# A change to a kernel

A Trainium2 kernel in Tile. Each change is traced through the code before it is run; then its result is given, and at the end why.

## The inputs

From the reference program:

~~~python
D_MODEL = 1024
BATCH = 1
SEQ = 1024
DEPTH = 2
DEC_BATCH = 8
DEC_SEQ = 8
PAST_LEN = 4096
PAGE_SIZE = 128
HEAD_DIM = 64
W_A = D_MODEL // 2
N_Q_HEADS = W_A // HEAD_DIM
N_KV_HEADS = 2
Q_PER_KV = N_Q_HEADS // N_KV_HEADS
W_KV = N_KV_HEADS * HEAD_DIM
WINDOW = 128
ROT_DIM = HEAD_DIM // 4
ROPE_THETA = 500000.0
MASK_VALUE = -1e30
CHUNK = 128
W_B = D_MODEL // 2
N_SG_GROUPS = 8
SG_GROUP_DIM = W_B // N_SG_GROUPS
W_C = D_MODEL // 2
HGRN_HEADS = 4
HGRN_DK = W_C // HGRN_HEADS
HGRN_CHUNK = 64
IN_SIZES = (W_A, W_KV, W_KV, W_A, W_B, W_B, W_B, W_C, W_C, W_C, W_C, D_MODEL, D_MODEL, D_MODEL)
IN_WIDTH = 2 * W_A + 2 * W_KV + 3 * W_B + 4 * W_C + 3 * D_MODEL
EPS = 1e-6
kernel_name = 'hybrid_swa_gmlp_hgrn2_step'
_drawn_inputs = setup_inputs
def setup_inputs(seed: int = 0) -> dict:
    key = jax.random.key(seed)
    ks = jax.random.split(key, 24)
    def nrm(k, shape, scale=1.0):
        return scale * jax.random.normal(k, shape, jnp.float32)
    return {
        'x_prompt': nrm(ks[0], (BATCH, SEQ, D_MODEL)),
        'x_sample': nrm(ks[1], (DEC_BATCH, DEC_SEQ, D_MODEL)),
        'cache_win_k': nrm(ks[2], (DEPTH, DEC_BATCH, WINDOW, N_KV_HEADS, HEAD_DIM)),
        'cache_win_v': nrm(ks[3], (DEPTH, DEC_BATCH, WINDOW, N_KV_HEADS, HEAD_DIM)),
        'state_hgrn': nrm(ks[4], (DEPTH, DEC_BATCH, HGRN_HEADS, HGRN_DK, HGRN_DK), 0.5),
        'c_prompt': nrm(ks[5], (BATCH, D_MODEL)),
        'c_sample': nrm(ks[6], (DEC_BATCH, D_MODEL)),
        'norm_g': 1.0 + nrm(ks[7], (DEPTH, D_MODEL), 0.05),
        'w_ada': nrm(ks[8], (DEPTH, D_MODEL, 3 * D_MODEL), D_MODEL ** -0.5),
        'b_ada': nrm(ks[9], (DEPTH, 3 * D_MODEL), 0.02),
        'w_in': nrm(ks[10], (DEPTH, D_MODEL, IN_WIDTH), D_MODEL ** -0.5),
        'q_norm_g': 1.0 + nrm(ks[11], (DEPTH, HEAD_DIM), 0.05),
        'k_norm_g': 1.0 + nrm(ks[12], (DEPTH, HEAD_DIM), 0.05),
        'sinks': nrm(ks[13], (DEPTH, N_Q_HEADS), 0.5),
        'sg_norm_g': 1.0 + nrm(ks[14], (DEPTH, W_B), 0.05),
        'w_spatial': nrm(ks[15], (DEPTH, N_SG_GROUPS, CHUNK, CHUNK), CHUNK ** -0.5),
        'b_spatial': 1.0 + nrm(ks[16], (DEPTH, N_SG_GROUPS, CHUNK), 0.02),
        'hgrn_lb': nrm(ks[17], (DEPTH, W_C)),
        'hgrn_norm_g': 1.0 + nrm(ks[18], (DEPTH, HGRN_DK), 0.05),
        'w_br_a': nrm(ks[19], (DEPTH, W_A, D_MODEL), W_A ** -0.5),
        'w_br_b': nrm(ks[20], (DEPTH, W_B, D_MODEL), W_B ** -0.5),
        'w_br_c': nrm(ks[21], (DEPTH, W_C, D_MODEL), W_C ** -0.5),
        'w_out': nrm(ks[22], (DEPTH, D_MODEL, D_MODEL), D_MODEL ** -0.5),
    }
def setup_inputs(seed=0):
    import zlib
    import numpy as np
    out = dict(_drawn_inputs(seed))
    spreads = {}
    factors = {'q_norm_g': 22.261, 'sinks': 47.445, 'b_spatial': 5.354, 'hgrn_norm_g': 3.147}
    for name, (base, spread) in spreads.items():
        noise = np.random.default_rng([zlib.crc32(name.encode()), seed]).standard_normal(out[name].shape)
        drawn = base * np.exp(spread * noise) if base else spread * noise
        out[name] = __import__('jax').numpy.asarray(drawn.astype(out[name].dtype))
    for name, factor in factors.items():
        out[name] = (out[name] * factor).astype(out[name].dtype)
    return out
~~~

## The kernel

This version passes the check below. Parts that the changes do not touch are left out, as marked.

~~~python
import math
import numpy as np
import concourse.bacc as bacc
import concourse.bass as bass
import concourse.tile as tile
from concourse import mybir
from concourse.bass_utils import run_bass_kernel_spmd
F32 = mybir.dt.float32
F32R = mybir.dt.float32r
I32 = mybir.dt.int32
U8 = mybir.dt.uint8
AF = mybir.ActivationFunctionType
ALU = mybir.AluOpType
AX = mybir.AxisListType
D = 1024
SEQ = 1024
NB = 8
TS = 8
NTOK = SEQ + NB * TS
EPS = 1e-6
NEG = -1e30
TINY = float(np.finfo(np.float32).tiny)
CH = [(0, 384), (384, 384), (768, 320)]
TT = [(i * 128, 128) for i in range(8)] + [(1024, 64)]
LEV = [1, 2, 4, 8, 16, 32, 64]
MLEV = [1, 2, 4, 8, 16]
def _columns():
    q, k, v, ga, ub, vb, gb, qc, fc, ic, gc, ma, mb, mc = np.cumsum(
        [0, 512, 128, 128, 512, 512, 512, 512, 512, 512, 512, 512, 1024, 1024])
# ... lines 30 to 51 stand in the diff
    c["mask_p"] = np.concatenate([prev, cur], 1).astype(f)
    ms = np.full((128, 2, 192), NEG, f)
# ... lines 54 to 77 left out
def _layout(x):
    f = np.float32
    a = {k: np.asarray(v) for k, v in x.items()}
    L = a["w_in"].shape[0]
    o = {}
    xt = np.concatenate([a["x_prompt"][0], a["x_sample"].reshape(NB * TS, D)], 0)
    o["xT"] = xt.T.reshape(8, 128, NTOK)
# ... lines 85 to 94 stand in the diff
    o["norm_g"] = a["norm_g"].reshape(L, 8, 128).transpose(0, 2, 1)
    o["qkg"] = np.broadcast_to(np.stack([a["q_norm_g"], a["k_norm_g"]], 1)[:, None], (L, 128, 2, 64))
    o["sink_p"] = np.broadcast_to(a["sinks"][:, None], (L, 128, 8))
# ... lines 98 to 115 left out
    for k, v in _consts().items():
        o["c_" + k] = np.ascontiguousarray(v)
    return o, L
# ... lines 119 to 130 stand in the diff
    dp = tc.alloc_tile_pool(name="dram", bufs=1, space=bass.MemoryType.DRAM)
    V, S, G, T = nc.vector, nc.scalar, nc.gpsimd, nc.tensor
    cnt = [0]
    def uid(s):
# ... lines 135 to 140 stand in the diff
    def bank(n="ps"):
        return px.tile([128, 512], F32, tag="aux", name=uid(n))
    def mbank():
        return pm.tile([128, 512], F32, tag="mm", name=uid("mm"))
    def v3(ap, b):
        return ap.rearrange("p (a b) -> p a b", b=b)
    def bc_in(ap, n):
        s = list(ap.shape)
        return ap.unsqueeze(len(s)).to_broadcast(s + [n])
    def bc_mid(ap, n):
        s = list(ap.shape)
        return ap.unsqueeze(1).to_broadcast([s[0], n] + s[1:])
    def cst(name, shape, dt=F32):
        t = cp.tile(shape, dt, tag="c_" + name, name="c_" + name)
# ... lines 155 to 165 stand in the diff
    V.tensor_mul(cT[:, :, 0:9], ctr, cts)
    mask_p = cst("mask_p", [128, 256])
    mask_h = cp.tile([128, len(MLEV), 64], U8, tag="mask_h", name="mask_h")
    mh = slab("mh")
    nc.sync.dma_start(v3(mh[:, 0:len(MLEV) * 64], 64), i["c_mask_h"])
# ... lines 171 to 187 stand in the diff
            V.scalar_tensor_tensor(y, a[:, :w], 1.5, y, ALU.add, ALU.mult)
    lbt = cp.tile([128, L, 4], F32, tag="lbt", name="lbt")
    oml = cp.tile([128, L, 4], F32, tag="oml", name="oml")
    def lower_bounds():
        raw = sm.tile([128, L, 4], F32, tag="lbr", name="lbr", bufs=1)
# ... lines 193 to 203 left out
        V.tensor_mul(raw, raw, bc_mid(mx, L))
        V.tensor_copy(lbt[:, 0], raw[:, 0])
        for l in range(1, L):
# ... lines 207 to 235 stand in the diff
        b = cp.tile([128, 24], F32, tag=f"bada{l}", name=f"bada{l}")
        nc.sync.dma_start(b, i["b_ada"][l])
        bada.append(b)
# ... lines 239 to 241 left out
    side = []
    def pump(n=1):
        for _ in range(n):
            for g in list(side):
                try:
                    next(g)
                except StopIteration:
                    side.remove(g)
    def drain(*gens):
        for g in gens:
            if g in side:
                side.remove(g)
            for _ in g:
                pass
    def prep(parts):
# ... lines 257 to 266 stand in the diff
        for m in range(0, MT_G, 2):
            units.append([(i["w_in"][l, m], 8, 0), (i["w_in"][l, m + 1], 8, 128)])
# ... lines 269 to 278 stand in the diff
            nxt[0] += 1
    def unit():
        w = ready.pop(0)
        return w
    class Main:
        first = False
# ... lines 285 to 289 left out
    M = Main()
    def f_mtile(w, off, kk, rhs, evac, npump=1):
        wh, wl = w
        for c, (t0, n) in enumerate(CH):
            ps = mbank()
            for k in range(kk):
                rh, rl = rhs(c, k)
                a, b = wh[:, k, off:off + 128], wl[:, k, off:off + 128]
                T.matmul(ps[:, 0:n], a, rh, start=k == 0, stop=False)
                T.matmul(ps[:, 0:n], b, rh, start=False, stop=False)
# ... lines 300 to 383 stand in the diff
        pss = bank("lvs")
        tot8 = None
        for a, m in enumerate(LEV):
# ... lines 387 to 417 left out
            av = A[:, 0:1024].rearrange("p (b two m) -> p b two m", two=2, m=m)
# ... lines 419 to 432 left out
        for u0 in (0, 4, 8):
# ... lines 434 to 443 left out
        for u0 in (0, 4):
# ... lines 445 to 448 left out
            for u in range(u0, u0 + 4):
# ... lines 450 to 452 left out
                else:
                    V.scalar_tensor_tensor(SA[:, u * 128:u * 128 + 128], SA[:, u * 128 - 128:u * 128],
# ... lines 455 to 461 stand in the diff
        og = slab("og")
        G.memset(og[64:128, 1024:1152], 0.0)
        junk = small("hj", 128, bufs=1)
        for u0 in (0, 4):
            po = bank("po")
            for u in range(u0, u0 + 4):
                d = po[:, (u - u0) * 128:(u - u0) * 128 + 128]
                if u > 0:
                    T.matmul(d, Q[:, u * 128:u * 128 + 128], SA[:, u * 128 - 128:u * 128], start=True, stop=False)
                T.matmul(d, A[:, u * 128:u * 128 + 128], v[:, u * 128:u * 128 + 128], start=u == 0, stop=True)
            for u in range(u0, u0 + 4):
# ... lines 473 to 478 stand in the diff
        T.matmul(po[0:64, 0:128], A[0:64, 1024:1088], v[0:64, 1024:1152], start=False, stop=True)
        S.activation(junk[0:64], po[0:64, 0:128], AF.Square, accum_out=ss[0:64, 8:9])
        V.tensor_mul(og[0:64, 1024:1152], po[0:64, 0:128], gcs[0:64, 1024:1152])
# ... lines 482 to 491 left out
        vv = small("hv", 9)
        V.tensor_scalar(vv, ss, 1.0 / 128, EPS, ALU.mult, ALU.add)
        rs = small("hr", 9)
# ... lines 495 to 498 left out
        for u0 in (0, 4, 8):
            pk = bank("yt")
            if u0 < 8:
                for u in range(4):
                    T.transpose(pk[:, u * 128:u * 128 + 128], og[:, (u0 + u) * 128:(u0 + u) * 128 + 128], ident)
                S.mul(yc[:, u0 * 128:u0 * 128 + 512], pk, hg)
            else:
                T.transpose(pk[:, 0:64], og[0:64, 1024:1152], ident[0:64, 0:64])
# ... lines 507 to 534 stand in the diff
        V.tensor_max(mx[:, 0:n], mx[:, 0:n], sink)
        V.tensor_scalar_mul(nm[:, 0:n], mx[:, 0:n], -1.0)
        es = small("ses", 8)
# ... lines 538 to 542 left out
        V.tensor_add(rsum[:, 0:n], rsum[:, 0:n], es[:, 0:n])
        V.reciprocal(rsum[:, 0:n], rsum[:, 0:n])
# ... lines 545 to 551 stand in the diff
        nc.gpsimd.dma_start(o["wvp"][l], v[:, 896:1024])
        nc.gpsimd.dma_start(o["wvs"][l, :, 120:128, :], v[0:64, 1024:1152])
        nc.gpsimd.dma_start(o["wvs"][l, :, 0:120, :], i["cv"][l, :, 8:128, :])
        KS = [[slab("ks", F32R) for _ in range(2)] for _ in range(2)]
        for n0 in (0, 4):
# ... lines 557 to 560 left out
            for a in range(2):
                p = pk[64 * a:64 * a + 64, :]
                hi, lo = KS[a]
# ... lines 564 to 567 left out
                yield
        kn = small("kn", 64, bufs=1)
        pk = bank("pkn")
# ... lines 571 to 583 stand in the diff
                S.copy(QS[0:64, a * 512:a * 512 + 512], p)
                V.tensor_sub(QS[64:128, a * 512:a * 512 + 512], p, QS[0:64, a * 512:a * 512 + 512].bitcast(F32))
            yield
            w = 256 if n else 128
            k0 = (n - 1) * 128 if n else 0
# ... lines 589 to 608 left out
            nh = 2 if n else 1
            for a in range(2):
                for hb in range(nh):
                    pt = bank("pt")
# ... lines 613 to 632 left out
                                    yst[:, 0:1024].rearrange("p (g t) -> p g t", g=4))
# ... lines 634 to 640 stand in the diff
        ck, cv = slab("ck"), slab("cv")
        nc.sync.dma_start(qt[:, 256:640], i["c_mask_s"].rearrange("p a b -> p (a b)"))
        mask_s = v3(qt[:, 256:640], 192)
# ... lines 644 to 666 left out
        pt, pn = bank("pts"), bank("ptn")
# ... lines 668 to 689 left out
    def vb_norm(l, VB, ss):
        V.tensor_add(ss[:, 0:9], ss[:, 0:9], ss[:, 9:18])
        V.tensor_scalar(ss[:, 0:9], ss[:, 0:9], 1.0 / 512, EPS, ALU.mult, ALU.add)
        rs = small("brs", 9)
        rsqrt(ss[:, 0:9], rs, 9)
        yield
        for j in range(4):
            for t, (t0, r) in enumerate(TT):
                d = VB[j][0:r, t * 128:t * 128 + 128]
                V.scalar_tensor_tensor(d, d, rs[0:r, t:t + 1], sgg[l][0:r, j * 128:j * 128 + 128], ALU.mult, ALU.mult)
            nc.gpsimd.dma_start(o["sgv"][l, :, j * 128:j * 128 + 128], VB[j][0:64, 1024:1152])
            yield
    def b_consts(l):
        a, b = slab("ws"), slab("ws2")
        ws[l], wss[l], sgg[l] = v3(a[:, 0:1024], 128), v3(b[0:64, 0:512], 64), b[:, 512:1024]
# ... lines 705 to 710 stand in the diff
        for g in gs:
            j, hf = g // 2, (g % 2) * 64
            pz = bank("pz")
            vv = v3(VB[j], 128)[:, :, hf:hf + 64]
# ... lines 715 to 734 left out
    qkg, qg8, sinkp, sinks, sgg, ws, wss, bsp, bsps = ({} for _ in range(9))
    def layer_consts(l):
        def ld(d, name, shape, src):
            t = cp.tile(shape, F32, tag=name, name=uid(name))
            nc.sync.dma_start(t, src)
            d[l] = t
        ld(qkg, "qkg", [128, 2, 64], i["qkg"][l])
        ld(sinkp, "sink_p", [128, 8], i["sink_p"][l])
        ld(sinks, "sink_s", [128, 4], i["sink_s"][l])
        ld(bsp, "bs", [128, 8], i["bs"][l])
        ld(bsps, "bs_s", [64, 8], i["bs_s"][l])
        t = cp.tile([128, 64], F32, tag="qg8", name=uid("qg8"))
        V.tensor_scalar_mul(t, qkg[l][:, 0, :], 0.125)
        qg8[l] = t
# ... lines 749 to 777 stand in the diff
                S.activation(f[:, t0:t0 + n], ps, AF.Sigmoid)
            def ev_q(c, t0, n, ps):
# ... lines 780 to 824 stand in the diff
        for u2 in range(2):
            s = [slab("vb"), slab("vb")]
            VB += s
            def ev_vb(t, r, ps):
                S.copy(s[0][0:r, t * 128:t * 128 + 128], ps[:, 0:128])
# ... lines 830 to 843 stand in the diff
            def ev_gb(t, r, ps):
                sg = small("gs", 256)
                S.activation(sg[0:r], ps, AF.Sigmoid)
                V.tensor_mul(sg[0:r], sg[0:r], ps)
# ... lines 848 to 854 stand in the diff
            yh, yl = [], []
            def load_y(src, gate):
                for kk in range(4):
                    y = slab("yr")
                    nc.sync.dma_start(y[:, 0:NTOK], src[kk])
                    if gate is not None:
                        g = slab("gr")
                        nc.sync.dma_start(g[:, 0:NTOK], gate[kk])
                        G.tensor_mul(y[:, 0:NTOK], y[:, 0:NTOK], g[:, 0:NTOK])
                    a, c = slab("yh", F32R), slab("yl", F32R)
                    split(a[:, 0:NTOK], c[:, 0:NTOK], y[:, 0:NTOK])
# ... lines 866 to 873 stand in the diff
            for j in range(8):
                w = unit()
                M.first = True
                sg = slab("sg")
                def ev_s(c, t0, n, ps):
                    S.activation(sg[:, t0:t0 + n], ps, AF.Sigmoid)
                f_mtile(w, 0, 8, rhs_h, ev_s)
                if j == 0:
                    drain(ly)
# ... lines 883 to 890 left out
                f_mtile(w, 128, 4, rhs_y, ev_m)
        drain(*side)
        Hm = new_H()
# ... lines 894 to 931 stand in the diff
    nc = bacc.Bacc("TRN2", target_bir_lowering=False, num_devices=1)
    ins = {k: nc.dram_tensor("in_" + k, a.shape, mybir.dt.from_np(a.dtype), kind="ExternalInput").ap()
# ... lines 934 to 944 stand in the diff
    yp = np.ascontiguousarray(y[:SEQ]).reshape(1, SEQ, D)
    ys = np.ascontiguousarray(y[SEQ:]).reshape(NB, TS, D)
# ... lines 947 to 949 left out
~~~

## The check

Each version is built for the chip and then run in the instruction-level simulator with its race detector on. The run must end, and the outputs must be finite and agree with the reference within bounds. A version can fail by a data race, a semaphore race, a deadlock, NaN or inf, wrong values, a read of memory that it has not written, or a refusal by the build. The simulator fills memory that was never written with NaN and refuses most reads of bytes that still belong to an earlier tile. Tile gives a tile its slot at its first write; tiles of one tag take their slots in the order in which the code first writes them, while other ready work may be reordered; a deadlock over slots is found when the kernel is built. The race detector takes semaphore waits and drains, with what follows from them, as order. Queue order serves between TensorE's matmuls and transposes, except in the row-tile case below; on another engine it does not order a compute instruction's write after an earlier compute instruction's read, whatever the distance. It also counts as data races, when nothing orders them, two engines on one PSUM bank and 32-partition quadrant, reads included; two matmuls from different row tiles of one tiling mode into one bank and quadrant; and two Pool instructions in which different Q7 cores both read or both write the same 16 partitions, the cores being counted from each operand's start partition. A wait on an engine's compute instruction covers its earlier compute instructions. Most reads of SBUF or PSUM bytes last written under another tensor's name are refused, padding included.

## Change 1, to the kernel above

~~~diff
--- before.py
+++ after.py
@@ -30,22 +30,23 @@
     r = np.arange(128)
     pair = lambda o, g: np.concatenate([o + g * 64 + np.arange(64), o + (4 + g) * 64 + np.arange(64)])
     t = []
-    for h in range(4):
-        t += [fc + h * 128 + r, qc + h * 128 + r, ic + h * 128 + r, gc + h * 128 + r]
     t += [pair(ga, g) for g in range(4)]
     t += [k + r, v + r]
     t += [pair(q, g) for g in range(4)]
+    for h in range(4):
+        t += [fc + h * 128 + r, qc + h * 128 + r, ic + h * 128 + r, gc + h * 128 + r]
     for o in (vb, ub, gb):
         t += [o + j * 128 + r for j in range(4)]
-    for o in (mc, ma, mb):
+    for o in (ma, mc, mb):
         t += [o + j * 128 + r for j in range(8)]
     return t
 COLS = _columns()
-MT_C, MT_GA, MT_KV, MT_Q, MT_VB, MT_UB, MT_GB, MT_G = 0, 16, 20, 22, 26, 30, 34, 38
+MT_GA, MT_KV, MT_Q, MT_C, MT_VB, MT_UB, MT_GB, MT_G = 0, 4, 6, 10, 26, 30, 34, 38
 def _consts():
     f = np.float32
     c = {}
     c["ident"] = np.eye(128, dtype=f)
+    c["sel"] = np.ascontiguousarray(np.tile(np.eye(32, dtype=f), (4, 1))[:, :10])
     i = np.arange(128)
     cur = np.where(i[None, :] <= i[:, None], f(0), f(NEG))
     prev = np.where(i[None, :] > i[:, None], f(0), f(NEG))
@@ -85,10 +86,10 @@
     w = a["w_in"][:, :, np.concatenate(COLS)].reshape(L, 8, 128, len(COLS), 128)
     o["w_in"] = w.transpose(0, 3, 2, 1, 4)
     perm = np.concatenate(COLS[MT_GA:MT_GA + 4]) - COLS[MT_GA][0]
-    wb = np.stack([a["w_br_c"], a["w_br_a"][:, perm], a["w_br_b"]], 1)
+    wb = np.stack([a["w_br_a"][:, perm], a["w_br_c"], a["w_br_b"]], 1)
     o["w_br"] = wb.reshape(L, 3, 4, 128, 8, 128).transpose(0, 1, 4, 3, 2, 5)
     o["w_out"] = a["w_out"].reshape(L, 8, 128, 8, 128).transpose(0, 3, 2, 1, 4)
-    o["w_ada"] = a["w_ada"].reshape(L, 8, 128, 3, 1024).transpose(0, 3, 1, 2, 4)
+    o["w_ada"] = a["w_ada"].reshape(L, 8, 128, 24, 128).transpose(0, 3, 2, 1, 4)
     c = np.concatenate([a["c_prompt"], a["c_sample"]], 0)
     o["cT"] = c.T.reshape(8, 128, 9).transpose(1, 0, 2)
     o["b_ada"] = a["b_ada"].reshape(L, 24, 128).transpose(0, 2, 1)
@@ -119,12 +120,14 @@
 def _outputs(L):
     return dict(yT=(8, 128, NTOK), wkp=(L, 128, 128), wvp=(L, 128, 128), hp=(L, 4, 128, 128),
                 wks=(L, NB, 128, 128), wvs=(L, NB, 128, 128), hs=(L, NB, 4, 128, 128), sgv=(L, 64, 512))
+NSLAB = 18
+SLABNAMES = set()
 def build(tc, i, o, L):
     nc = tc.nc
     cp = tc.alloc_tile_pool(name="const", bufs=1)
     hp = tc.alloc_tile_pool(name="h", bufs=1)
     wp = tc.alloc_tile_pool(name="w", bufs=2)
-    sp = tc.alloc_tile_pool(name="slab", bufs=18)
+    sp = tc.alloc_tile_pool(name="slab", bufs=NSLAB)
     sm = tc.alloc_tile_pool(name="small", bufs=2)
     pm = tc.alloc_tile_pool(name="pmm", bufs=4, space=bass.MemoryType.PSUM)
     px = tc.alloc_tile_pool(name="paux", bufs=4, space=bass.MemoryType.PSUM)
@@ -135,6 +138,7 @@
         cnt[0] += 1
         return f"{s}_{cnt[0]}"
     def slab(n="s", dt=F32):
+        SLABNAMES.add(n)
         return sp.tile([128, 1152], dt, tag="slab", name=uid(n))
     def small(n, w, dt=F32, bufs=2):
         return sm.tile([128, w], dt, tag=n, name=uid(n), bufs=bufs)
@@ -155,11 +159,12 @@
         nc.sync.dma_start(t, i["c_" + name])
         return t
     ident = cst("ident", [128, 128])
+    sel = cst("sel", [128, 10])
     ones = cp.tile([128, 128], F32, tag="ones", name="ones")
     V.memset(ones, 1.0)
     cT = cp.tile([128, 8, 32], F32, tag="cT", name="cT")
-    ctr = sm.tile([128, 8, 9], F32, tag="ctr", name="ctr", bufs=1)
-    cts = sm.tile([128, 8, 9], F32, tag="cts", name="cts", bufs=1)
+    ctr = v3(slab("ctr")[:, 0:72], 9)
+    cts = v3(slab("cts")[:, 0:72], 9)
     nc.sync.dma_start(ctr, i["cT"])
     G.memset(cT, 0.0)
     S.activation(cts, ctr, AF.Sigmoid)
@@ -171,17 +176,13 @@
     V.tensor_copy(mask_h, v3(mh[:, 0:len(MLEV) * 64], 64))
     cos = cst("cos", [128, 9, 8])
     sin = cst("sin", [128, 9, 8])
-    tril = cst("tril", [128, 128])
-    trilb = cst("trilb", [64, 64])
     blk = cst("blk", [64, 8])
-    qb_s = cp.tile([128, 8, 64], F32, tag="qb_s", name="qb_s")
-    G.memset(qb_s, 0.0)
     def rsqrt(v, out, w):
-        y = out
-        it = small("rs_i", w, I32)
+        y, r = out, out.shape[0]
+        it = small("rs_i", 18, I32)[0:r]
         V.tensor_scalar(it[:, :w], v.bitcast(I32), 1, None, ALU.arith_shift_right)
         V.tensor_scalar(y.bitcast(I32), it[:, :w], -1, 0x5F3759DF, ALU.mult, ALU.add)
-        a = small("rs_a", w)
+        a = small("rs_a", 18)[0:r]
         for _ in range(3):
             V.tensor_mul(a[:, :w], y, y)
             V.scalar_tensor_tensor(a[:, :w], a[:, :w], -0.5, v, ALU.mult, ALU.mult)
@@ -207,29 +208,32 @@
             V.tensor_add(lbt[:, l], lbt[:, l - 1], raw[:, l])
         V.tensor_sub(lbt, lbt, bc_mid(raw[:, 0], L))
         V.tensor_scalar(oml, lbt, -1.0, 1.0, ALU.mult, ALU.add)
-    def ada(l, adaT, adaA, rounds):
-        for r in rounds:
+    def ada(l, kts):
+        adaT = ada_t[l]
+        for p in range(0, len(kts), 2):
             ps = bank("ada")
-            for k in range(8):
+            for a in range(2):
                 wa = slab("wa")
-                nc.sync.dma_start(wa[:, 0:1024], i["w_ada"][l, r, k])
-                for c in range(4):
-                    T.matmul(ps[32 * c:32 * c + 32, 0:256], cT[:, k, :], wa[:, c * 256:c * 256 + 256],
-                             start=k == 0, stop=k == 7, tile_position=(0, 32 * c))
-                yield
+                nc.sync.dma_start(v3(wa[:, 0:1024], 128), i["w_ada"][l, kts[p + a]])
+                for e in range(2):
+                    for c in range(4):
+                        k = 2 * c + e
+                        T.matmul(ps[32 * c:32 * c + 32, a * 128:a * 128 + 128], cT[:, k, :],
+                                 wa[:, k * 128:k * 128 + 128], start=e == 0, stop=e == 1, tile_position=(0, 32 * c))
             sb = slab("adas")
             S.copy(sb[:, 0:256], ps[:, 0:256])
             yield
             pt = bank("adat")
-            for hf in range(2):
-                T.transpose(pt[:, hf * 128:hf * 128 + 128], sb[:, hf * 128:hf * 128 + 128], ident)
-            av = adaT[:, r * 8:r * 8 + 8, :].rearrange("p (c h) n -> p c h n", h=2)
-            bv = bada[l][:, r * 8:r * 8 + 8].rearrange("p (c h) -> p c h", h=2)
-            for hf in range(2):
-                V.tensor_add(av[:, :, hf, :], v3(pt[:, hf * 128:hf * 128 + 128], 32)[:, :, 0:9],
-                             bc_in(bv[:, :, hf], 9))
-            if r == 1:
-                V.scalar_tensor_tensor(adaA, adaT[:, 8:16, :], 1.0, bc_in(gnorm[l][:, :], 9), ALU.add, ALU.mult)
+            for a in range(2):
+                T.matmul(pt[:, a * 16:a * 16 + 10], sb[:, a * 128:a * 128 + 128], sel, start=True, stop=True)
+            for a in range(2):
+                kt = kts[p + a]
+                d, b = adaT[:, kt, :], bada[l][:, kt:kt + 1]
+                if 8 <= kt < 16:
+                    V.tensor_scalar(d, pt[:, a * 16:a * 16 + 9], b, 1.0, ALU.add, ALU.add)
+                    V.tensor_scalar_mul(d, d, gnorm[l][:, kt - 8:kt - 7])
+                else:
+                    V.tensor_scalar_add(d, pt[:, a * 16:a * 16 + 9], b)
             yield
     bada, gnorm = [], []
     for l in range(L):
@@ -257,10 +261,12 @@
         wh = wp.tile([128, 8, 256], F32R, tag="wh", name=uid("wh"))
         wl = wp.tile([128, 8, 256], F32R, tag="wl", name=uid("wl"))
         for ap, kk, off in parts:
-            raw = wp.tile([128, 8, 128], F32, tag="wr", name=uid("wr"), bufs=2)
-            nc.sync.dma_start(raw[:, 0:kk], ap)
-            S.copy(wh[:, 0:kk, off:off + 128], raw[:, 0:kk])
-            V.tensor_sub(wl[:, 0:kk, off:off + 128], raw[:, 0:kk], wh[:, 0:kk, off:off + 128].bitcast(F32))
+            for k0 in range(0, kk, 4):
+                raw = wp.tile([128, 4, 128], F32, tag="wr", name=uid("wr"), bufs=3)
+                nc.sync.dma_start(raw, ap[:, k0:k0 + 4])
+                hi = wh[:, k0:k0 + 4, off:off + 128]
+                S.copy(hi, raw)
+                V.tensor_sub(wl[:, k0:k0 + 4, off:off + 128], raw, hi.bitcast(F32))
         return wh, wl
     units = []
     for l in range(L):
@@ -269,10 +275,11 @@
         for b in range(3):
             for j in range(8):
                 units.append([(i["w_in"][l, MT_G + 8 * b + j], 8, 0), (i["w_br"][l, b, j], 4, 128)])
-        for j in range(0, 8, 2):
+        for j in range(0, 4, 2):
             units.append([(i["w_out"][l, j], 8, 0), (i["w_out"][l, j + 1], 8, 128)])
     ready = []
     nxt = [0]
+    NPC = 2
     def prefetch():
         if nxt[0] < len(units):
             ready.append(prep(units[nxt[0]]))
@@ -300,84 +307,102 @@
                 T.matmul(ps[:, 0:n], a, rl, start=False, stop=k == kk - 1)
             evac(c, t0, n, ps[:, 0:n])
             M.group_end(npump)
-    def t_unit(H, evac, npump=1):
+    def t_unit(H, Hs, evac, npump=1):
         wh, wl = unit()
         M.first = True
         for t, (t0, r) in enumerate(TT):
             c, off = t // 3, (t % 3) * 128
             ps = mbank()
-            for k in range(8):
-                a, b = H[c][:, 0, k, off:off + r], H[c][:, 1, k, off:off + r]
-                T.matmul(ps[0:r, 0:256], a, wh[:, k, :], start=k == 0, stop=False)
-                T.matmul(ps[0:r, 0:256], a, wl[:, k, :], start=False, stop=False)
-                T.matmul(ps[0:r, 0:256], b, wh[:, k, :], start=False, stop=k == 7)
-            evac(t, r, ps[0:r, 0:256])
+            if r == 128:
+                for k in range(8):
+                    a, b = H[c][:, 0, k, off:off + r], H[c][:, 1, k, off:off + r]
+                    T.matmul(ps[:, 0:256], a, wh[:, k, :], start=k == 0, stop=False)
+                    T.matmul(ps[:, 0:256], a, wl[:, k, :], start=False, stop=False)
+                    T.matmul(ps[:, 0:256], b, wh[:, k, :], start=False, stop=k == 7)
+                evac(t, r, ps[:, 0:256])
+            else:
+                for k in range(8):
+                    a = Hs[:, k, :]
+                    T.matmul(ps[:, 0:256], a, wh[:, k, :], start=k == 0, stop=False)
+                    T.matmul(ps[:, 0:256], a, wl[:, k, :], start=False, stop=k == 7)
+                tm = small("gs", 256)
+                S.copy(tm[0:64], ps[64:128, 0:256])
+                V.tensor_add(tm[0:64], tm[0:64], ps[0:64, 0:256])
+                evac(t, r, tm[0:64])
             M.group_end(npump)
+    def sample_h(H2):
+        hs = hp.tile([128, 8, 128], F32R, tag="Hs", name=uid("Hs"))
+        S.copy(hs[:, :, 0:64], H2[:, 0, :, 256:320].bitcast(F32))
+        S.copy(hs[:, :, 64:128], H2[:, 1, :, 256:320].bitcast(F32))
+        return hs
     def split(dst_h, dst_l, src):
         S.copy(dst_h, src)
         V.tensor_sub(dst_l, src, dst_h.bitcast(F32))
     def new_H():
         return [hp.tile([128, 2, 8, n], F32R, tag=f"H{c}", name=uid("H")) for c, (t0, n) in enumerate(CH)]
-    def pre_norm(X, ssq, adaT, adaA):
+    def chunk(n="u"):
+        return slab(n)
+    def rstd_bc(c, ssq):
+        t0, n = CH[c]
+        tl = [(a, min(128, n - a)) for a in range(0, n, 128)]
         ps = bank("ss")
-        for t, (t0, r) in enumerate(TT):
-            T.matmul(ps[0:r, t:t + 1], ssq[:, t0:t0 + r], ones[:, 0:1], start=True, stop=True)
-        vv = small("nv", 9)
-        V.memset(vv[:, 8:9], 1.0)
-        V.tensor_scalar(vv[:, 0:8], ps[:, 0:8], 1.0 / D, EPS, ALU.mult, ALU.add)
-        V.tensor_scalar(vv[0:64, 8:9], ps[0:64, 8:9], 1.0 / D, EPS, ALU.mult, ALU.add)
-        rs = small("nr", 9)
-        rsqrt(vv, rs, 9)
-        dg = slab("dg")
-        for t, (t0, r) in enumerate(TT):
-            V.tensor_scalar_mul(dg[0:r, t0:t0 + r], ident[0:r, 0:r], rs[0:r, t:t + 1])
-        H = new_H()
-        for c, (t0, n) in enumerate(CH):
-            pb = bank("rb")
-            if c < 2:
-                T.matmul(pb[:, 0:n], ones, dg[:, t0:t0 + n], start=True, stop=True)
-            else:
-                T.matmul(pb[:, 0:256], ones, dg[:, t0:t0 + 256], start=True, stop=True)
-                T.matmul(pb[:, 256:320], ones[0:64, :], dg[0:64, 1024:1088], start=True, stop=True)
-            npr = min(n, SEQ - t0)
-            for k in range(8):
-                u = slab("nu")
-                V.tensor_mul(u[:, 0:n], X[k][:, t0:t0 + n], pb[:, 0:n])
-                V.tensor_scalar(u[:, 0:npr], u[:, 0:npr], adaA[:, k, 0:1], adaT[:, k, 0:1], ALU.mult, ALU.add)
-                if npr < n:
-                    us = v3(u[:, npr:n], TS)
-                    V.tensor_mul(us, us, bc_in(adaA[:, k, 1:9], TS))
-                    V.tensor_add(us, us, bc_in(adaT[:, k, 1:9], TS))
-                split(H[c][:, 0, k, :], H[c][:, 1, k, :], u[:, 0:n])
-        return H
-    def sumsq(X, k, ssq):
-        if k == 0:
-            S.activation(ssq[:, 0:NTOK], X[:, 0:NTOK], AF.Square)
-        else:
-            q = slab("sq")
-            S.activation(q[:, 0:NTOK], X[:, 0:NTOK], AF.Square)
-            V.tensor_add(ssq[:, 0:NTOK], ssq[:, 0:NTOK], q[:, 0:NTOK])
+        for t, (a, r) in enumerate(tl):
+            T.matmul(ps[0:r, t:t + 1], ssq[:, a:a + r], ones[:, 0:1], start=True, stop=True)
+        vv = small("nv", 3)
+        V.memset(vv, 1.0)
+        nf = n // 128
+        V.tensor_scalar(vv[:, 0:nf], ps[:, 0:nf], 1.0 / D, EPS, ALU.mult, ALU.add)
+        if nf < 3:
+            V.tensor_scalar(vv[0:64, 2:3], ps[0:64, 2:3], 1.0 / D, EPS, ALU.mult, ALU.add)
+        rs = small("nr", 3)
+        rsqrt(vv, rs, 3)
+        dg = chunk()
+        for t, (a, r) in enumerate(tl):
+            V.tensor_scalar_mul(dg[0:r, a:a + r], ident[0:r, 0:r], rs[0:r, t:t + 1])
+        pb = bank("rb")
+        nn = nf * 128
+        T.matmul(pb[:, 0:nn], ones, dg[:, 0:nn], start=True, stop=True)
+        if nn < n:
+            T.matmul(pb[:, nn:n], ones[0:64, :], dg[0:64, nn:n], start=True, stop=True)
+        return pb
+    def modulate(l, k, u, t0, n):
+        npr = max(0, min(n, SEQ - t0))
+        adaT = ada_t[l]
+        if npr:
+            V.tensor_scalar(u[:, 0:npr], u[:, 0:npr], adaT[:, 8 + k, 0:1], adaT[:, k, 0:1], ALU.mult, ALU.add)
+        if npr < n:
+            us = v3(u[:, npr:n], TS)
+            V.tensor_mul(us, us, bc_in(adaT[:, 8 + k, 1:9], TS))
+            V.tensor_add(us, us, bc_in(adaT[:, k, 1:9], TS))
+    def norm_chunk(l, c, X, ssq, Hc):
+        t0, n = CH[c]
+        pb = rstd_bc(c, ssq)
+        yield
+        for k in range(8):
+            u = chunk()
+            V.tensor_mul(u[:, 0:n], X[k], pb[:, 0:n])
+            modulate(l, k, u, t0, n)
+            split(Hc[:, 0, k, :], Hc[:, 1, k, :], u[:, 0:n])
+            if k % 2:
+                yield
     def hgrn(l, h, f, q, v, gcs, spill):
         V.tensor_scalar(f[:, 0:NTOK], f[:, 0:NTOK], oml[:, l, h:h + 1], lbt[:, l, h:h + 1], ALU.mult, ALU.add)
         V.tensor_scalar_max(f[:, 0:NTOK], f[:, 0:NTOK], TINY)
         K = slab("hk")
         V.tensor_scalar(K[:, 0:NTOK], f[:, 0:NTOK], -1.0, 1.0, ALU.mult, ALU.add)
-        e = slab("he")
+        Q = slab("hq")
+        V.tensor_mul(Q[:, 0:NTOK], q[:, 0:NTOK], f[:, 0:NTOK])
+        e = q
         G.tensor_mul(e[:, 0:NTOK], q[:, 0:NTOK], K[:, 0:NTOK])
-        Q = q
-        V.tensor_mul(Q[:, 0:NTOK], Q[:, 0:NTOK], f[:, 0:NTOK])
-        s0 = slab("s0")
-        nc.sync.dma_start(v3(s0[:, 0:1024], 128), i["s0"][l, h])
-        yield
-        pd = bank("dg")
-        for t, (t0, r) in enumerate(TT):
-            T.matmul(pd[0:r, t:t + 1], e[:, t0:t0 + r], ones[:, 0:1], start=True, stop=True)
-        dg = small("hd", 9)
-        V.tensor_copy(dg[:, 0:8], pd[:, 0:8])
-        V.tensor_copy(dg[0:64, 8:9], pd[0:64, 8:9])
+        yield
         A = slab("ha")
-        G.tensor_mul(v3(A[:, 0:1024], 128), bc_mid(ident, 8), bc_in(dg[:, 0:8], 128))
-        G.tensor_scalar_mul(A[0:64, 1024:1088], ident[0:64, 0:64], dg[0:64, 8:9])
+        for u0 in (0, 4):
+            pd = bank("dg")
+            T.matmul(pd, ones, e[:, u0 * 128:u0 * 128 + 512], start=True, stop=True)
+            V.tensor_mul(v3(A[:, u0 * 128:u0 * 128 + 512], 128), v3(pd, 128), bc_mid(ident, 4))
+        pd = bank("dgs")
+        T.matmul(pd[:, 0:64], ones, e[:, 1024:1088], start=True, stop=True)
+        V.tensor_mul(A[0:64, 1024:1088], pd[0:64, 0:64], ident[0:64, 0:64])
         tt = slab("ht")
         tot = f[:, 0:NTOK]
         off = 0
@@ -455,7 +480,10 @@
                                            tot[:, u:u + 1], d, ALU.mult, ALU.add)
             yield
         nc.gpsimd.dma_start(o["hp"][l, h], SA[:, 896:1024])
-        qd = qb_s.rearrange("p b (c t) -> p (b c) t", t=TS)
+        qb = slab("qb")
+        G.memset(qb[:, 0:512], 0.0)
+        qb_s = v3(qb[:, 0:512], 64)
+        qd = v3(qb[:, 0:512], TS)
         V.tensor_copy(qd[:, 0:64:9, :], v3(Q[:, 1024:1088], TS))
         ss = small("hss", 9)
         V.memset(ss[:, 8:9], 1.0)
@@ -473,6 +501,8 @@
                 S.activation(junk, po[:, (u - u0) * 128:(u - u0) * 128 + 128], AF.Square, accum_out=ss[:, u:u + 1])
             V.tensor_mul(og[:, u0 * 128:u0 * 128 + 512], po, gcs[:, u0 * 128:u0 * 128 + 512])
             yield
+        s0 = slab("s0")
+        nc.sync.dma_start(v3(s0[:, 0:1024], 128), i["s0"][l, h])
         po = bank("pos")
         for b in range(8):
             T.matmul(po[0:64, 0:128], qb_s[:, b, :], s0[:, b * 128:b * 128 + 128], start=b == 0, stop=False)
@@ -507,28 +537,30 @@
                 S.mul(yc[:, 1024:1088], pk[:, 0:64], hg)
             yield
         nc.gpsimd.dma_start(spill[h], yc[:, 0:NTOK])
-    def norm_rope(s, g):
+    def norm_rope(s, r, t, nt, nh, g):
+        w, m = nt * nh * 64, nt * nh
+        s = s[0:r, 0:w]
         sq = slab("rq")
-        S.activation(sq, s, AF.Square)
+        S.activation(sq[0:r, 0:w], s, AF.Square)
         ss = small("rss", 18)
-        V.tensor_reduce(ss, v3(sq, 64), AX.X, ALU.add)
-        V.tensor_scalar(ss, ss, 1.0 / 64, EPS, ALU.mult, ALU.add)
+        V.tensor_reduce(ss[0:r, 0:m], v3(sq[0:r, 0:w], 64), AX.X, ALU.add)
+        V.tensor_scalar(ss[0:r, 0:m], ss[0:r, 0:m], 1.0 / 64, EPS, ALU.mult, ALU.add)
         rs = small("rrs", 18)
-        rsqrt(ss, rs, 18)
-        V.tensor_mul(v3(s, 64), v3(s, 64), bc_in(rs, 64))
-        G.tensor_mul(v3(s, 64), v3(s, 64), bc_mid(g, 18))
-        yield
-        s4 = s.rearrange("p (a h d) -> p a h d", h=2, d=64)
+        rsqrt(ss[0:r, 0:m], rs[0:r, 0:m], m)
+        V.tensor_mul(v3(s, 64), v3(s, 64), bc_in(rs[0:r, 0:m], 64))
+        G.tensor_mul(v3(s, 64), v3(s, 64), bc_mid(g[0:r], m))
+        yield
+        s4 = s.rearrange("p (a h d) -> p a h d", h=nh, d=64)
         x1, x2 = s4[:, :, :, 0:8], s4[:, :, :, 8:16]
-        cb = cos.unsqueeze(2).to_broadcast([128, 9, 2, 8])
-        sb = sin.unsqueeze(2).to_broadcast([128, 9, 2, 8])
-        t = [sq[:, j * 144:j * 144 + 144].rearrange("p (a h d) -> p a h d", h=2, d=8) for j in range(4)]
-        V.tensor_mul(t[0], x1, cb)
-        V.tensor_mul(t[1], x2, sb)
-        V.tensor_mul(t[2], x1, sb)
-        V.tensor_mul(t[3], x2, cb)
-        V.tensor_sub(x1, t[0], t[1])
-        V.tensor_add(x2, t[2], t[3])
+        cb = cos[0:r, t:t + nt].unsqueeze(2).to_broadcast([r, nt, nh, 8])
+        sb = sin[0:r, t:t + nt].unsqueeze(2).to_broadcast([r, nt, nh, 8])
+        x = [sq[0:r, j * 144:j * 144 + 8 * m].rearrange("p (a h d) -> p a h d", h=nh, d=8) for j in range(4)]
+        V.tensor_mul(x[0], x1, cb)
+        V.tensor_mul(x[1], x2, sb)
+        V.tensor_mul(x[2], x1, sb)
+        V.tensor_mul(x[3], x2, cb)
+        V.tensor_sub(x1, x[0], x[1])
+        V.tensor_add(x2, x[2], x[3])
         yield
     def softmax(P, cols, mx, sink, n, w):
         nm = small("snm", 8)
@@ -545,7 +577,7 @@
         for a in range(n):
             V.tensor_scalar_mul(cols(a), cols(a), rsum[:, a:a + 1])
     def attention(l, q, k, v, spill):
-        yield from norm_rope(k, qkg[l][:, 1, :])
+        yield from norm_rope(k, 128, 0, 9, 2, qkg[l][:, 1, :])
         nc.gpsimd.dma_start(o["wkp"][l], k[:, 896:1024])
         nc.gpsimd.dma_start(o["wks"][l, :, 120:128, :], k[0:64, 1024:1152])
         nc.gpsimd.dma_start(o["wks"][l, :, 0:120, :], i["ck"][l, :, 8:128, :])
@@ -571,13 +603,17 @@
         T.transpose(pk[:, 0:64], k[0:64, 1024:1152], ident[0:64, 0:64])
         S.copy(kn, pk[:, 0:64])
         yield
-        for g in range(4):
-            yield from norm_rope(q[g], qg8[l])
+        yield from norm_rope(q[0], 128, 0, 2, 8, qg8[l])
         yst = None
         for n in range(8):
+            if n % 2 == 0:
+                p = n // 2 + 1
+                nr = norm_rope(q[p], 128 if p < 4 else 64, 2 * p, 2 if p < 4 else 1, 8, qg8[l])
+                yield from nr
             pq = bank("pq")
             for g in range(4):
-                T.transpose(pq[:, g * 128:g * 128 + 128], q[g][:, n * 128:n * 128 + 128], ident)
+                o_ = (n % 2) * 512 + g * 128
+                T.transpose(pq[:, g * 128:g * 128 + 128], q[n // 2][:, o_:o_ + 128], ident)
             QS = slab("qs", F32R)
             for a in range(2):
                 p = pq[64 * a:64 * a + 64, :]
@@ -634,7 +670,7 @@
             yield
         pq = bank("pqs")
         for g in range(4):
-            T.transpose(pq[:, g * 64:g * 64 + 64], q[g][0:64, 1024:1152], ident[0:64, 0:64])
+            T.transpose(pq[:, g * 64:g * 64 + 64], q[4][0:64, g * 128:g * 128 + 128], ident[0:64, 0:64])
         qt = slab("qts")
         S.copy(qt[:, 0:256].rearrange("p (b g t) -> p g b t", b=8, g=4),
                pq[:, 0:256].rearrange("p (g b t) -> p g b t", g=4, b=8))
@@ -705,6 +741,9 @@
         nc.sync.dma_start(ws[l], i["ws"][l])
         nc.sync.dma_start(wss[l], i["ws_s"][l])
         nc.sync.dma_start(sgg[l], i["sg_g"][l])
+        tril, trilb = b[:, 1024:1152], a[0:64, 1024:1088]
+        nc.sync.dma_start(tril, i["c_tril"])
+        nc.sync.dma_start(trilb, i["c_trilb"])
         G.tensor_mul(ws[l], ws[l], bc_mid(tril, 8))
         G.tensor_mul(wss[l], wss[l], bc_mid(trilb, 8))
     def spatial(l, VB, UB, gs):
@@ -749,29 +788,88 @@
         t = cp.tile([128, 1], F32, tag="hg", name=uid("hg"))
         nc.sync.dma_start(t, i["hg"][l])
         return t
-    X = []
-    ssq = slab("ssq")
-    lower_bounds()
-    ada_t = []
-    for l in range(L):
-        ada_t.append((cp.tile([128, 24, 9], F32, tag=f"adaT{l}", name=f"adaT{l}"),
-                      cp.tile([128, 8, 9], F32, tag=f"adaA{l}", name=f"adaA{l}")))
-    prefetch()
+    ada_t = [cp.tile([128, 24, 9], F32, tag=f"adaT{l}", name=f"adaT{l}") for l in range(L)]
+    w_first = prep(units[0])
+    nxt[0] = 1
+    X, ssq = [], slab("ssq")
     for k in range(8):
         x = slab("x")
         nc.sync.dma_start(x[:, 0:NTOK], i["xT"][k])
         X.append(x)
-        sumsq(x, k, ssq)
-    for _ in ada(0, *ada_t[0], (1, 0)):
-        pass
-    side.append(ada(0, *ada_t[0], (2,)))
+        if k == 0:
+            S.activation(ssq[:, 0:NTOK], x[:, 0:NTOK], AF.Square)
+        else:
+            sq = slab("sq")
+            S.activation(sq[:, 0:NTOK], x[:, 0:NTOK], AF.Square)
+            V.tensor_add(ssq[:, 0:NTOK], ssq[:, 0:NTOK], sq[:, 0:NTOK])
+    H = new_H()
+    rbs = slab("rbs")
+    for c, (t0, n) in enumerate(CH):
+        pb = rstd_bc(c, ssq[:, t0:t0 + n])
+        S.copy(rbs[:, t0:t0 + n], pb[:, 0:n])
+    for k in range(8):
+        (G if k % 2 else V).tensor_mul(X[k][:, 0:NTOK], X[k][:, 0:NTOK], rbs[:, 0:NTOK])
     x_dram = i["xT"]
+    lower_bounds()
     for l in range(L):
-        adaT, adaA = ada_t[l]
-        hg = layer_consts(l)
-        H = pre_norm(X, ssq, adaT, adaA)
         rhs_h = lambda c, k: (H[c][:, 0, k, :], H[c][:, 1, k, :])
         yd = [dp.tile([4, 128, NTOK], F32, tag=f"y{l}{b}", name=f"y{l}{b}") for b in range(4)]
+        def ev_ga(ga):
+            def ev(c, t0, n, ps):
+                S.activation(ga[:, t0:t0 + n], ps, AF.Sigmoid)
+                V.tensor_mul(ga[:, t0:t0 + n], ga[:, t0:t0 + n], ps)
+            return ev
+        if l == 0:
+            wh, wl = w_first
+            pss = [[mbank() if m * 3 + c < 4 else bank("first") for c in range(3)] for m in range(2)]
+            for k in range(8):
+                for _ in ada(0, [k, 8 + k]):
+                    pass
+                modulate(0, k, X[k][:, 0:NTOK], 0, NTOK)
+                for c, (t0, n) in enumerate(CH):
+                    split(H[c][:, 0, k, :], H[c][:, 1, k, :], X[k][:, t0:t0 + n])
+                for m in range(2):
+                    for c, (t0, n) in enumerate(CH):
+                        ps = pss[m][c]
+                        rh, rl = rhs_h(c, k)
+                        a, b = wh[:, k, m * 128:m * 128 + 128], wl[:, k, m * 128:m * 128 + 128]
+                        T.matmul(ps[:, 0:n], a, rh, start=k == 0, stop=False)
+                        T.matmul(ps[:, 0:n], b, rh, start=False, stop=False)
+                        T.matmul(ps[:, 0:n], a, rl, start=False, stop=k == 7)
+                if k == 3:
+                    prefetch()
+            for m in range(2):
+                ga = slab("ga")
+                ev = ev_ga(ga)
+                for c, (t0, n) in enumerate(CH):
+                    ev(c, t0, n, pss[m][c][:, 0:n])
+                nc.gpsimd.dma_start(yd[3][m], ga[:, 0:NTOK])
+            del X, ssq, rbs, x, sq
+            side.append(ada(0, list(range(16, 24))))
+        hg = layer_consts(l)
+        for g2 in range(1 if l == 0 else 0, 2):
+            w = unit()
+            M.first = True
+            for j in range(2):
+                ga = slab("ga")
+                f_mtile(w, 128 * j, 8, rhs_h, ev_ga(ga))
+                nc.gpsimd.dma_start(yd[3][2 * g2 + j], ga[:, 0:NTOK])
+        Hs = sample_h(H[2])
+        k, v = slab("ts"), slab("ts")
+        G.memset(k[64:128, 1024:1152], 0.0)
+        def ev_copy(a, b):
+            def ev(t, r, ps):
+                S.copy(a[0:r, t * 128:t * 128 + 128], ps[:, 0:128])
+                S.copy(b[0:r, t * 128:t * 128 + 128], ps[:, 128:256])
+            return ev
+        t_unit(H, Hs, ev_copy(k, v))
+        q = [slab("tq") for _ in range(5)]
+        for u2 in range(2):
+            def ev_q2(t, r, ps):
+                o_ = (t % 2) * 512 + u2 * 256
+                S.copy(q[t // 2][0:r, o_:o_ + 256], ps)
+            t_unit(H, Hs, ev_q2)
+        side.append(attention(l, q, k, v, yd[0]))
         for h in range(4):
             f, q = slab("f"), slab("q")
             def ev_f(c, t0, n, ps):
@@ -780,45 +878,18 @@
                 S.mul(q[:, t0:t0 + n], ps, 128.0 ** -0.5)
             w = unit()
             M.first = True
-            f_mtile(w, 0, 8, rhs_h, ev_f)
-            f_mtile(w, 128, 8, rhs_h, ev_q)
+            f_mtile(w, 0, 8, rhs_h, ev_f, NPC)
+            f_mtile(w, 128, 8, rhs_h, ev_q, NPC)
             v, gcs = slab("v"), slab("gc")
             def ev_vg(t, r, ps):
                 S.copy(v[0:r, t * 128:t * 128 + 128], ps[:, 0:128])
                 g = gcs[0:r, t * 128:t * 128 + 128]
                 S.activation(g, ps[:, 128:256], AF.Sigmoid)
                 V.tensor_mul(g, g, ps[:, 128:256])
-            t_unit(H, ev_vg)
-            side.append(hgrn(l, h, f, q, v, gcs, yd[0]))
-        for g2 in range(2):
-            w = unit()
-            M.first = True
-            for j in range(2):
-                ga = slab("ga")
-                def ev_ga(c, t0, n, ps):
-                    S.activation(ga[:, t0:t0 + n], ps, AF.Sigmoid)
-                    V.tensor_mul(ga[:, t0:t0 + n], ga[:, t0:t0 + n], ps)
-                f_mtile(w, 128 * j, 8, rhs_h, ev_ga)
-                nc.gpsimd.dma_start(yd[3][2 * g2 + j], ga[:, 0:NTOK])
-        def t_slabs(n):
-            s = [slab("ts") for _ in range(n)]
-            for x in s:
-                G.memset(x[64:128, 1024:1152], 0.0)
-            return s
-        def ev_copy(a, b):
-            def ev(t, r, ps):
-                S.copy(a[0:r, t * 128:t * 128 + 128], ps[:, 0:128])
-                S.copy(b[0:r, t * 128:t * 128 + 128], ps[:, 128:256])
-            return ev
-        k, v = t_slabs(2)
-        t_unit(H, ev_copy(k, v))
-        q = []
-        for _ in range(2):
-            s = t_slabs(2)
-            q += s
-            t_unit(H, ev_copy(*s))
-        drain(*side)
-        side.append(attention(l, q, k, v, yd[1]))
+            t_unit(H, Hs, ev_vg, NPC)
+            if h == 0:
+                drain(*side)
+            side.append(hgrn(l, h, f, q, v, gcs, yd[1]))
         VB, UB = [], []
         bss = small("bss", 18)
         V.memset(bss, 1.0)
@@ -830,14 +901,13 @@
                 S.copy(s[1][0:r, t * 128:t * 128 + 128], ps[:, 128:256])
                 jk = small("gs", 256)
                 S.activation(jk[0:r], ps, AF.Square, accum_out=bss[0:r, u2 * 9 + t:u2 * 9 + t + 1])
-            t_unit(H, ev_vb, 4)
+            t_unit(H, Hs, ev_vb)
         b_consts(l)
-        vn = vb_norm(l, VB, bss)
-        side.append(vn)
+        side.append(vb_norm(l, VB, bss))
         for u2 in range(2):
             s = [slab("ub"), slab("ub")]
             UB += s
-            t_unit(H, ev_copy(*s), 4)
+            t_unit(H, Hs, ev_copy(*s))
         drain(*side)
         for u2 in range(2):
             spatial(l, VB, UB, range(4 * u2, 4 * u2 + 4))
@@ -848,7 +918,7 @@
                 for j in range(2):
                     d = UB[2 * u2 + j][0:r, t * 128:t * 128 + 128]
                     V.tensor_mul(d, d, sg[0:r, j * 128:j * 128 + 128])
-            t_unit(H, ev_gb)
+            t_unit(H, Hs, ev_gb)
             side.append(yb_out(UB, (2 * u2, 2 * u2 + 1), yd[2]))
         merged = []
         for b in range(3):
@@ -866,8 +936,8 @@
                     yh.append(a)
                     yl.append(c)
                     yield
-            ly = load_y(yd[b], yd[3] if b == 1 else None)
-            if b == 2:
+            ly = load_y(yd[b], yd[3] if b == 0 else None)
+            if b != 1:
                 drain(*side)
             side.append(ly)
             rhs_y = lambda c, k: (yh[k][:, CH[c][0]:CH[c][0] + CH[c][1]], yl[k][:, CH[c][0]:CH[c][0] + CH[c][1]])
@@ -894,38 +964,77 @@
         for c, (t0, n) in enumerate(CH):
             for j in range(8):
                 split(Hm[c][:, 0, j, :], Hm[c][:, 1, j, :], merged[j][:, t0:t0 + n])
-        rhs_m = lambda c, k: (Hm[c][:, 0, k, :], Hm[c][:, 1, k, :])
-        if l + 1 < L:
-            side.append(ada(l + 1, *ada_t[l + 1], (1, 0, 2)))
-            ssq = slab("ssq")
+        del yh, yl, merged
+        last = l + 1 == L
+        if not last:
+            H = new_H()
             x_new = dp.tile([8, 128, NTOK], F32, tag=f"x{l}", name=f"x{l}")
         else:
             x_new = o["yT"]
-        X = []
-        for j in range(8):
-            if j % 2 == 0:
-                w = unit()
-                M.first = True
-            x = slab("x")
-            nc.sync.dma_start(x[:, 0:NTOK], x_dram[j])
-            def ev_o(c, t0, n, ps):
-                npr = min(n, SEQ - t0)
-                V.scalar_tensor_tensor(x[:, t0:t0 + npr], ps[:, 0:npr], adaT[:, 16 + j, 0:1], x[:, t0:t0 + npr],
+        wo = {}
+        def load_wo(j):
+            a, b = slab("woh", F32R), slab("wol", F32R)
+            a, b = v3(a[:, 0:1024], 128), v3(b[:, 0:1024], 128)
+            for k0 in (0, 4):
+                raw = wp.tile([128, 4, 128], F32, tag="wr", name=uid("wr"), bufs=3)
+                nc.sync.dma_start(raw, i["w_out"][l, j][:, k0:k0 + 4])
+                S.copy(a[:, k0:k0 + 4], raw)
+                V.tensor_sub(b[:, k0:k0 + 4], raw, a[:, k0:k0 + 4].bitcast(F32))
+            wo[j] = (a, b, 0)
+        for j in (0, 2):
+            a, b = unit()
+            wo[j], wo[j + 1] = (a, b, 0), (a, b, 128)
+            prefetch() if j == 0 else None
+        for c, (t0, n) in enumerate(CH):
+            ssq = chunk("ssqc")
+            xs = [slab("x") for _ in range(3)]
+            X = [xs[j // 3][:, (j % 3) * 384:(j % 3) * 384 + n] for j in range(8)]
+            npr = min(n, SEQ - t0)
+            for j in range(8):
+                if c == 0 and j + 4 < 8:
+                    load_wo(j + 4)
+                x = X[j]
+                nc.sync.dma_start(x, x_dram[j][:, t0:t0 + n])
+                wh, wl, off = wo[j]
+                ps = mbank()
+                for k in range(8):
+                    a, b = wh[:, k, off:off + 128], wl[:, k, off:off + 128]
+                    rh, rl = Hm[c][:, 0, k, :], Hm[c][:, 1, k, :]
+                    T.matmul(ps[:, 0:n], a, rh, start=k == 0, stop=False)
+                    T.matmul(ps[:, 0:n], b, rh, start=False, stop=False)
+                    T.matmul(ps[:, 0:n], a, rl, start=False, stop=k == 7)
+                V.scalar_tensor_tensor(x[:, 0:npr], ps[:, 0:npr], ada_t[l][:, 16 + j, 0:1], x[:, 0:npr],
                                        ALU.mult, ALU.add)
                 if npr < n:
                     tm = small("om", 64)
-                    V.tensor_mul(v3(tm, TS), v3(ps[:, npr:n], TS), bc_in(adaT[:, 16 + j, 1:9], TS))
-                    V.tensor_add(x[:, SEQ:NTOK], x[:, SEQ:NTOK], tm)
-            f_mtile(w, 128 * (j % 2), 8, rhs_m, ev_o)
-            nc.gpsimd.dma_start(x_new[j], x[:, 0:NTOK])
-            if l + 1 < L:
-                sumsq(x, j, ssq)
-                X.append(x)
+                    V.tensor_mul(v3(tm, TS), v3(ps[:, npr:n], TS), bc_in(ada_t[l][:, 16 + j, 1:9], TS))
+                    V.tensor_add(x[:, npr:n], x[:, npr:n], tm)
+                nc.sync.dma_start(x_new[j][:, t0:t0 + n], x)
+                if not last:
+                    if j == 0:
+                        S.activation(ssq[:, 0:n], x, AF.Square)
+                    else:
+                        sq = chunk()
+                        S.activation(sq[:, 0:n], x, AF.Square)
+                        V.tensor_add(ssq[:, 0:n], ssq[:, 0:n], sq[:, 0:n])
+                pump(1)
+            if c == 0 and not last:
+                side.append(ada(l + 1, [kt for a in range(8) for kt in (a, 8 + a)] + list(range(16, 24))))
+            if c == 1:
+                prefetch()
+            if not last:
+                if c == 1:
+                    drain(*side)
+                side.append(norm_chunk(l + 1, c, X, ssq, H[c]))
         drain(*side)
         x_dram = x_new
     for p in (dp, px, pm, sm, sp, wp, hp, cp):
         p.release()
-MANUAL = False
+ET = mybir.EngineType
+ORDERED = {ET.Pool, ET.SP}
+def scheduled(tc, ins, ous, L):
+    with tc.manual_schedule(engines=ORDERED):
+        build(tc, ins, ous, L)
 def kernel(**inputs):
     arrays, L = _layout(inputs)
     outs = _outputs(L)
@@ -934,11 +1043,7 @@
            for k, a in arrays.items()}
     ous = {k: nc.dram_tensor("out_" + k, s, F32, kind="ExternalOutput").ap() for k, s in outs.items()}
     with tile.TileContext(nc) as tc:
-        if MANUAL:
-            with tc.manual_schedule():
-                build(tc, ins, ous, L)
-        else:
-            build(tc, ins, ous, L)
+        scheduled(tc, ins, ous, L)
     r = run_bass_kernel_spmd(nc, [{"in_" + k: a for k, a in arrays.items()}], core_ids=[0])
     r = {k: np.asarray(r.results[0]["out_" + k]) for k in outs}
     y = r["yT"].reshape(D, NTOK).T
~~~

### Trace

1. The hunks in order.
- `_columns`, `MT_*`: weight tiles reordered to ga, k/v, q, C, vb, ub, gb; gates ma, mc, mb.
- New constant `sel` [128,10]; `w_br` order a, c, b; `w_ada` becomes (L, 24, 128, 8, 128).
- `NSLAB` = 18; `ctr`, `cts`, `tril`, `trilb`, `qb_s` move into slabs.
- `rsqrt` scratch fixed at width 18, rows `[0:r]`.
- `ada` works on pairs of column tiles, banks "ada" and "adat" (tag `aux`, 4 slots).
- `prep` uses `wr` [128,4,128], bufs=3; `units` keeps two `w_out` units; `NPC` = 2.
- `t_unit` stacks the sample tile in `Hs`; new `rstd_bc`, `modulate`, `norm_chunk`.
- `hgrn`: new slab `hq`, `e = q`, diagonal by ones-matmul, `qb` and `s0` later.
- `norm_rope`, `attention`: q held as five slabs by token tile.
- Main loop: fused layer-0 start, attention before HGRN, chunk-major output, layer 1's `ada` as a side task.
- `manual_schedule` on Pool and SP.

2. Column indices. ga 0..3, k/v 4..5, q 6..9, C 10..25, vb 26, ub 30, gb 34, gates 38: equal to `MT_*`. Branch b=0 is `ma`, `w_br_a[:, perm]`, `yd[0]` (attention) with gate `yd[3]`; b=1 is `mc`, `w_br_c`, `yd[1]`. The orders agree.

3. `ada` arithmetic. Quadrant c accumulates k = 2c, 2c+1. Group a=0 closes (`stop=e == 1`) before a=1's `start` clears the bank's bits, and only bits are cleared, so columns 0:128 keep their data. `sel` sums partitions 32c+n over c; `cT` columns 9..31 are zero by `G.memset(cT, 0.0)`. `pt[:, a*16:a*16+10]` is written, nine columns read. For `[k, 8+k]`, kt = 8+k gets (x + b + 1)·`gnorm[:, k]`, which `modulate` reads as `adaT[:, 8 + k]`.

4. PSUM at the layer-0 start. m·3+c < 4 gives four `mm` slots; (1,1) and (1,2) hold two `aux` slots to k=7. `ada` has the other two; `ps` is released by `S.copy(sb..., ps)` before `pt` is needed. `prefetch()` at k=3 takes the second `wh`/`wl` slot. Slabs: eight `x`, `rbs`, two `wa`, `adas`, well under 18.

5. `t_unit`, sample tile. `Hs` columns 0:64 are hi, 64:128 lo, so `ps[0:64]` + `ps[64:128]` is (hi+lo)·(wh+wl). `S.copy(tm[0:64], ps[64:128, ...])` reads quadrants 2, 3; the add has one SBUF and one PSUM input. `tm` has tag `gs`, bufs=2. In `ev_gb`, `sg` is the next `gs` tile and needs the slot of tile t=7's `sg`, whose readers precede; two live tiles fit two slots. `V.tensor_mul(sg[0:r], sg[0:r], ps)` has both SBUF inputs at partition 0.

6. Unwritten reads. `rstd_bc` with c=2: n=320, nf=2; `ones × dg[:, 0:256]` reads only diagonal blocks plus off-diagonal? Each write `dg[0:r, a:a + r]` is a full ident block, 128 rows for a = 0, 128; columns 256:320 are read on rows 0:64 only. `vv[64:128, 2]` is 1.0 from `V.memset(vv, 1.0)`. `v[64:128, 1024:1152]` loses its memset; printed reads are `v[0:64, 1024:1152]`, the rest of the sample attention is left out. `k` keeps its memset for the 128-row `norm_rope`. `q[4]` is written `[0:64, 0:512]` and normed with r=64, w=512. `q[p]` is normed at n = 2p−2, before its transposes at n = 2p.

7. `hgrn`. `Q` reads `q` on VectorE before `G.tensor_mul(e, q, K)` overwrites it, a tile dependency. `pd[p, j]` = Σ e[:, j]; times `ident` gives the diagonal. `qb[:, 0:512]` is zeroed before the strided copy.

8. Unit supply. `Main.group_end` is left out; from `M.first = True` it issues the prefetch after the first group. At the output, unit j=0 is ready from the last merge unit, `prefetch()` loads j=2, both `wh` slots stay held until chunk 2. `prefetch()` at c=1 writes a third `wh`, which needs j=0's slot, freed by chunk 2's matmuls j=0,1.

9. Can that wait close a cycle? `prep` loads four `wr` pieces with bufs=3. Pieces 1..3 load; piece 4's `nc.sync.dma_start(raw, ...)` needs a slot freed by `S.copy(hi, raw)` and the `V.tensor_sub` that reads `raw` after it, and the copy needs the `wh` slot. SP is in `ORDERED`, so chunk 2's `nc.sync.dma_start(x, x_dram[j]...)` and stores sit behind it. Chunk 2's matmuls j=0,1 need `Hm[2]`, `wo[0..1]` and `mm` slots only. The `mm` slots held by chunk 1's j=4..7 are freed by evacuations whose `x` loads precede the prefetch on SP. Matmuls j=0,1 therefore run without chunk 2's `x`, `wh` frees, and this cycle is open, provided ScalarE and VectorE may be reordered; they are not in `ORDERED`.

10. After that prefetch, at c=1, `drain(*side)` writes the remaining `ada(1)` work. `pump(1)` over eight j advances four pairs of twelve; eight remain, with `wa` loads on SP behind piece 4. TensorE is not in `ORDERED`, so chunk 2's j=0,1 may pass these `ada` matmuls; banks differ in tag (`mm` against `aux`). That path is also open.

11. Trace order against data. `norm_chunk(l + 1, 0, ...)` is appended at the end of c=0, directly after `side.append(ada(l + 1, ...))`; the drain comes only at c=1. Pumps during c=1:
- pump 1: `ada` matmuls pair (0,8); `norm_chunk` runs `rstd_bc`.
- pump 2: `ada` writes kt 0, 8; `norm_chunk` runs k=0 and k=1, yielding at `if k % 2`.
`modulate(1, 1, ...)` reads `adaT[:, 9, 0:1]` and `adaT[:, 1, 0:1]`. Pair (1,9) has its matmuls at pump 3 and its writes at pump 4. Dependencies follow trace order, so this read precedes the write; the write waits on the read.
- pump 3: k=2,3 read kt 10, 2, 11, 3, written at pumps 6 and 8.
- pump 5: k=6,7 read kt 14, 15, written only in the drain.
`ada_t[1]` is tile `adaT1`, with no memset and no earlier writer; `drain(*side)` before c=1 does not occur. Columns 1 and 9 are never written before the read, on every schedule. Under the stated rules those bytes are either NaN-filled or refused as a read of unwritten memory. NaN as a scalar would spread through `H[0]` of layer 1 to the outputs.

12. Remaining places. `H = new_H()` for layer 1 shares tags with `Hm`; `H[0]` is first written after chunk 0's matmuls, so bufs=1 suffices. `rhs_h` binds the new `H`. Slabs in the output phase: eight `wo`, two sets of three `x` and `ssqc`, then `wa`, `adas`, `u`, `sq` among two free slots, 16 held of 18; chunk 0's four are freed only when `norm_chunk` ends, and each transient frees without needing a third slot. Slab pressure during attention with HGRN inputs (q five, KS four, v, f, q, v, gc, transients) is tight and depends on lines left out. SBUF adds `Hs` 4096 B, offset by `wr` (−2048 B), `qb_s` (−2048 B), `tril`, `trilb`; the net is a decrease.

13. Weighing. A slot deadlock at build (steps 9, 10, 12) would come first but is only possible; the traced cycles stay open. The read of `adaT[:, 9, 0:1]` and `adaT[:, 1, 0:1]` of layer 1 in `modulate` before `ada` writes them is certain. `adaT1` is a fresh constant tile, and the first event is the read of never-written bytes; NaN is the second reading. The forecast is a failure at that read.

Verdict before the run: it reads memory that it has not written, or goes out of bounds (chance of passing: 3 in 100).

### Result

The version read memory that it had not written, or went out of bounds.

~~~text
RuntimeError: Attempt to read data for sbuf tensor adaT1_116 (id: 25) accessed memory that's uninitialized
~~~

## Trying a fix

Step 11 found it: `adaT1_116` in the message is layer 1's `adaT1`, read by `modulate` from the `norm_chunk` appended at c=0 while `ada(1)` is still pending. The repair must finish `ada(1)` first, so the drain belongs at c=0, before that append.

~~~diff
--- before.py
+++ after.py
@@ -1024,5 +1024,5 @@
                 prefetch()
             if not last:
-                if c == 1:
+                if c == 0:
                     drain(*side)
                 side.append(norm_chunk(l + 1, c, X, ssq, H[c]))
~~~

All twelve pairs of `ada(1)` are written before any `norm_chunk` is appended. That generator needs six advances and gets eight pumps, so it ends inside the next chunk without the old drain. At the moved drain twelve slabs are held, plus at most one `wa` and one `adas`, under 18. The `wh` wait of step 9 remains but has no `ada` work behind it. A later race or numeric fault may have been hidden. Chance of passing: 77 in 100.

The patched version passed the check.

The run confirms that draining `ada(1)` before `norm_chunk` is appended cures the fault and that the wait of step 9 builds; it was not run on a chip. The drain also finishes columns 16..23, which `modulate` never reads. It gives up interleaving `ada(1)` with chunk 1: 24 `wa` loads now precede chunk 1's `x` loads on SP. The forecast's "at most one `wa`" is what the drain needs, not a bound on what is held: six slabs are free there, so two `wa` loads may hold slots at once, still within 18. The printed layer-0 start needs no mending, since `ada(0, [k, 8 + k])` is exhausted before `modulate(0, k, ...)`.

## Why change 1 failed

The rule is the check's: bytes must be written before they are read, and Tile takes dependencies from the order in which the code emits accesses. A write emitted after a read waits for that read and cannot supply it.

Before the change, the layer-end `drain(*side)` finished layer 1's `ada` before `pre_norm` ran. On a chip the early read would take stale SBUF bytes as scale and shift, corrupting layer 1's chunk 0 (not run).

The trace in hindsight. Step 11 decided it; its pump counts recount correctly (pair a written at pump 2a+2, pairs 4..11 in the drain).

Step 12 is false in "chunk 0's four are freed only when `norm_chunk` ends". `xs[0]` (k = 0..2) is last read at pump 3 and `ssqc` at pump 1, so they free earlier.

The failing version reached its run, so the slot-deadlock doubts of steps 9, 10 and 12 are settled: the build found none. Its message shows that the read is refused rather than passing NaN. Step 8 guessed at the left-out `Main.group_end`; steps 6 and 12 rested partly on left-out attention lines. The patched version passed with the lines of steps 6 and 8 untouched, so they hide no fault that the check finds.

To carry over. When a producer and its consumer become generators pumped in turn, count per pump which indices each has emitted, and check that every read of a fresh tile is emitted after its write or after a drain of the producer.
